# Weight staging phase: deeper staging ring, fewer second-pass loads, and scaling folded into the high/low split

A Trainium2 kernel in raw Bass, reviewed for correctness before it was run.

## The reference

~~~python
import jax, jax.numpy as jnp
from jax import lax
import numpy as np
D_MODEL = 1024
BATCH = 1
SEQ = 4096
DEPTH = 1
CHUNK = 64
D_MIX = D_MODEL
D_RWKV = D_MIX // 2
HEAD_DIM = 64
N_HEADS_RWKV = D_RWKV // HEAD_DIM
D_CONV = D_MIX - D_RWKV
CONV_WIDTH = 31
DECAY_LORA = 64
AAA_LORA = 64
MV_LORA = 32
N_SHIFT = 4 * D_RWKV + DECAY_LORA + AAA_LORA
N_IN = N_SHIFT + 3 * D_CONV
RMS_EPS = 1e-6
GN_EPS = 64e-5
LN_EPS = 1e-5
kernel_name = 'hybrid_rwkv7_conformer_conv_trunk'
def rmsnorm(x, g):
    xf = x.astype(jnp.float32)
    y = xf * lax.rsqrt(jnp.mean(xf * xf, axis=-1, keepdims=True) + RMS_EPS)
    return (y * g.astype(jnp.float32)).astype(x.dtype)
def layer_norm(x, g, b):
    xf = x.astype(jnp.float32)
    mu = jnp.mean(xf, axis=-1, keepdims=True)
    var = jnp.mean(jnp.square(xf - mu), axis=-1, keepdims=True)
    y = (xf - mu) * lax.rsqrt(var + LN_EPS) * g.astype(jnp.float32) + b.astype(jnp.float32)
    return y.astype(x.dtype)
def group_norm_heads(o, g, b):
    mu = jnp.mean(o, axis=-1, keepdims=True)
    var = jnp.mean(jnp.square(o - mu), axis=-1, keepdims=True)
    return (o - mu) * lax.rsqrt(var + GN_EPS) * g.astype(jnp.float32) + b.astype(jnp.float32)
def token_shift(p, mu):
    prev = jnp.pad(p, ((0, 0), (1, 0), (0, 0)))[:, :-1]
    return p + (prev - p) * mu
def split_heads(t):
    B, S, _ = t.shape
    return t.reshape(B, S, N_HEADS_RWKV, HEAD_DIM)
def wkv7_scan(r, w, k, v, kk, a):
    B, S, H, N = r.shape
    def step(state, inp):
        r_t, w_t, k_t, v_t, kk_t, a_t = inp
        sa = jnp.einsum('bhvk,bhk->bhv', state, -kk_t)
        state = (state * w_t[:, :, None, :]
                 + sa[..., None] * (kk_t * a_t)[:, :, None, :]
                 + v_t[..., None] * k_t[:, :, None, :])
        y = jnp.einsum('bhvk,bhk->bhv', state, r_t)
        return state, y
    xs = tuple(jnp.moveaxis(t.astype(jnp.float32), 1, 0) for t in (r, w, k, v, kk, a))
    s0 = jnp.zeros((B, H, N, N), jnp.float32)
    _, ys = lax.scan(step, s0, xs)
    return jnp.moveaxis(ys, 0, 1)
def causal_depthwise_conv(x, w, b):
    K, C = w.shape
    out = lax.conv_general_dilated(
        x, w[:, None, :].astype(x.dtype), window_strides=(1,), padding=[(K - 1, 0)],
        dimension_numbers=('NWC', 'WIO', 'NWC'), feature_group_count=C)
    return out + b
def setup_inputs(seed: int = 0) -> dict:
    key = jax.random.key(seed)
    ks = jax.random.split(key, 24)
    f32 = jnp.float32
    nrm = lambda k, shape, s: jax.random.normal(k, shape, f32) * s
    L, Lv = DEPTH, DEPTH - 1
    return {
        'x': nrm(ks[0], (BATCH, SEQ, D_MODEL), 1.0),
        'pre_g': 1.0 + nrm(ks[1], (L, D_MODEL), 0.05),
        'post_g': 1.0 + nrm(ks[2], (L, D_MODEL), 0.05),
        'w_in': nrm(ks[3], (L, D_MODEL, N_IN), D_MODEL ** -0.5),
        'mu_shift': jax.random.uniform(ks[4], (L, N_SHIFT), f32),
        'w0': jax.random.uniform(ks[5], (L, D_RWKV), f32, -5.0, 0.0),
        'w_up': nrm(ks[6], (L, DECAY_LORA, D_RWKV), 0.5 * DECAY_LORA ** -0.5),
        'a0': nrm(ks[7], (L, D_RWKV), 0.1),
        'a_up': nrm(ks[8], (L, AAA_LORA, D_RWKV), AAA_LORA ** -0.5),
        'v0': nrm(ks[9], (Lv, D_RWKV), 0.1),
        'v_down': nrm(ks[10], (Lv, D_RWKV, MV_LORA), D_RWKV ** -0.5),
        'v_up': nrm(ks[11], (Lv, MV_LORA, D_RWKV), MV_LORA ** -0.5),
        'k_k': 0.85 + nrm(ks[12], (L, D_RWKV), 0.05),
        'k_a': 1.0 + nrm(ks[13], (L, D_RWKV), 0.05),
        'r_k': nrm(ks[14], (L, N_HEADS_RWKV, HEAD_DIM), 0.1),
        'gn_g': 1.0 + nrm(ks[15], (L, D_RWKV), 0.05),
        'gn_b': nrm(ks[16], (L, D_RWKV), 0.01),
        'dw_w': nrm(ks[17], (L, CONV_WIDTH, D_CONV), CONV_WIDTH ** -0.5),
        'dw_b': nrm(ks[18], (L, D_CONV), 0.01),
        'ln_g': 1.0 + nrm(ks[19], (L, D_CONV), 0.05),
        'ln_b': nrm(ks[20], (L, D_CONV), 0.01),
        'w_out': nrm(ks[21], (L, D_MIX, D_MODEL), D_MIX ** -0.5),
    }
def reference(x, pre_g, post_g, w_in, mu_shift, w0, w_up, a0, a_up, v0, v_down, v_up,
              k_k, k_a, r_k, gn_g, gn_b, dw_w, dw_b, ln_g, ln_b, w_out):
    B, S, _ = x.shape
    H, N = N_HEADS_RWKV, HEAD_DIM
    v_first = None
    for l in range(DEPTH):
        h = rmsnorm(x, pre_g[l])
        p = h @ w_in[l]
        ps = token_shift(p[..., :N_SHIFT], mu_shift[l])
        r, k, v, z_r = (ps[..., i * D_RWKV:(i + 1) * D_RWKV] for i in range(4))
        wd = ps[..., 4 * D_RWKV:4 * D_RWKV + DECAY_LORA]
        ad = ps[..., 4 * D_RWKV + DECAY_LORA:]
        w_log = -jax.nn.softplus(-(w0[l] + jnp.tanh(wd) @ w_up[l])) - 0.5
        decay = jnp.exp(-jnp.exp(w_log.astype(jnp.float32)))
        a = jax.nn.sigmoid(a0[l] + ad @ a_up[l])
        if l == 0:
            v_first = v
        else:
            nu = jax.nn.sigmoid(v0[l - 1] + (v @ v_down[l - 1]) @ v_up[l - 1])
            v = v + (v_first - v) * nu
        kk = split_heads(k * k_k[l]).astype(jnp.float32)
        kk = kk * lax.rsqrt(jnp.maximum(jnp.sum(kk * kk, axis=-1, keepdims=True), 1e-24))
        k = k * (1.0 + (a - 1.0) * k_a[l])
        rh, kh, vh = split_heads(r), split_heads(k), split_heads(v)
        o = wkv7_scan(rh, split_heads(decay), kh, vh, kk, split_heads(a))
        o = group_norm_heads(o, gn_g[l].reshape(H, N), gn_b[l].reshape(H, N))
        o = o + jnp.sum(rh * kh * r_k[l], axis=-1, keepdims=True).astype(jnp.float32) * vh.astype(jnp.float32)
        y_rwkv = o.reshape(B, S, D_RWKV).astype(x.dtype) * jax.nn.silu(z_r)
        pc = p[..., N_SHIFT:]
        u, gt, z_c = (pc[..., i * D_CONV:(i + 1) * D_CONV] for i in range(3))
        c = causal_depthwise_conv(u * jax.nn.sigmoid(gt), dw_w[l], dw_b[l])
        c = layer_norm(c, ln_g[l], ln_b[l])
        y_conv = jax.nn.silu(c) * jax.nn.silu(z_c)
        out = jnp.concatenate([y_rwkv, y_conv], axis=-1) @ w_out[l]
        x = x + rmsnorm(out, post_g[l])
    return x
_drawn_inputs = setup_inputs
def setup_inputs(seed=0):
    import zlib
    import numpy as np
    out = dict(_drawn_inputs(seed))
    spreads = {}
    factors = {'w_up': 3.283, 'gn_b': 8.0, 'dw_b': 7.358, 'ln_b': 8.0}
    for name, (base, spread) in spreads.items():
        noise = np.random.default_rng([zlib.crc32(name.encode()), seed]).standard_normal(out[name].shape)
        drawn = base * np.exp(spread * noise) if base else spread * noise
        out[name] = __import__('jax').numpy.asarray(drawn.astype(out[name].dtype))
    for name, factor in factors.items():
        out[name] = (out[name] * factor).astype(out[name].dtype)
    return out
~~~

## The kernel before

This version passed the check below.

Parts that the change does not touch are left out, as marked.

~~~python
import math
from contextlib import ExitStack
import numpy as np
import concourse.bass as bass
from concourse import mybir
from concourse.alu_op_type import AluOpType as ALU
F32 = mybir.dt.float32
F32R = mybir.dt.float32r
F16 = mybir.dt.float16
I32 = mybir.dt.int32
ACT = mybir.ActivationFunctionType
AX = mybir.AxisListType.X
RMAX = bass.bass_isa.ReduceOp.max
P = 128
SEQ, D = 4096, 1024
DR = 512
DC = 512
NP = DR // P
HD = 64
NH = DR // HD
CH = 64
TAPS = 31
HALO = TAPS - 1
LORA = 64
NSH = 4 * DR + 2 * LORA
NU = NSH // P
NIN = NSH + 3 * DC
KB = D // P
TB = 512
NB = SEQ // TB
TT = 128
JT = TB // TT
RB = 256
NRB = SEQ // RB
RJ = RB // TT
NT = SEQ // TT
KAPPA = float(np.exp(-0.5))
H_SCALE = 1024.0
W_TOP = 16384.0
RMS_EPS, GN_EPS, LN_EPS = 1e-6, 64e-5, 1e-5
CREDIT = 1
LEVELS = (2, 4, 8, 16, 32)
def shape_constants():
    s = np.arange(P)[:, None]
    t = np.arange(P)[None, :]
    same = s // CH == t // CH
    tc = np.arange(CH)[None, :]
    parts = {
        "ident": s == t,
        "tri": same & (s <= t),
        "pair0": (t % 2 == 1) & (s == t - 1),
        "mask_r": s % CH <= tc,
        "mask_a": s % CH < tc,
        "heads": s // HD == t // HD,
        "sel2": s // HD == np.arange(2)[None, :],
        "mean": np.full((P, P), 1.0 / DC),
    }
    for b in LEVELS:
        parts[f"level{b}"] = (s // b % 2 == 1) & (tc // b == s // b // 2)
    place, at = {}, 0
    for name, a in parts.items():
        place[name] = (at, a.shape[1])
        at += a.shape[1]
    return np.concatenate([a.astype(np.float32) for a in parts.values()], axis=1), place
class Chain:
    def __init__(self, eng, sem):
        self.eng, self.sem, self.n = eng, sem, 0
    def mark(self, ins):
        ins.then_inc(self.sem, 1)
        self.n += 1
        return self.n
    def wait(self, n):
        self.eng.wait_ge(self.sem, n)
    def link(self, ins):
        self.wait(self.mark(ins))
    def restart(self):
        if self.n:
            self.wait(self.n)
            self.eng.sem_clear(self.sem)
        self.n = 0
def rsqrt_small(v, chain, x, y, t):
    chain.link(v.tensor_scalar(y.bitcast(I32), x.bitcast(I32), 1, None, ALU.logical_shift_right))
    chain.link(v.tensor_scalar(y.bitcast(I32), y.bitcast(I32), -1.0, float(0x5F3759DF), ALU.mult, ALU.add))
    for _ in range(3):
        chain.link(v.tensor_tensor(t, x, y, ALU.mult))
        chain.link(v.scalar_tensor_tensor(t, t, -0.5, y, ALU.mult, ALU.mult))
        chain.link(v.scalar_tensor_tensor(y, t, 1.5, y, ALU.add, ALU.mult))
def weights_phase(nc, w_in, pre_g, whi_r, wlo_r, whi_c, wlo_c, unscale):
    with ExitStack() as ctx:
        sb = lambda name, shape, dt=F32: ctx.enter_context(nc.sbuf_tensor(name, shape, dt))
        sem = lambda name: ctx.enter_context(nc.semaphore(name))
        wbuf = sb("w_stage", [P, 3, NIN])
        wmax = sb("w_max", [P, KB])
        gcol = sb("pre_g_col", [P, KB])
        m2 = sb("w_m2", [P, 2])
        m2a = sb("w_m2a", [P, 2])
        pw = sb("w_pow", [P, 4])
        gs = sb("pre_g_scaled", [P, KB])
        w_loaded = [sem(f"w_loaded{b}") for b in range(3)]
        g_loaded = sem("g_loaded")
        w_freed = sem("w_freed")
        w_ready = sem("w_scaled")
        hi_done = sem("w_hi_done")
        max_ready = sem("w_max_ready")
        max_all = sem("w_max_all")
        vch = sem("w_vchain")
        block = ctx.enter_context(nc.Block())
        @block.sync
        def _(sp):
            with nc.allow_non_contiguous_dma("64 columns of one number"):
                sp.dma_start(gcol[:], pre_g.rearrange("a (k p) -> p (a k)", p=P)).then_inc(g_loaded, 16)
            for n in range(2 * KB):
                if n >= 3:
                    sp.wait_ge(w_freed, n - 2)
                kb = n % KB
                sp.dma_start(wbuf[:, n % 3, :], w_in[0, kb * P:(kb + 1) * P, :]).then_inc(w_loaded[n % 3], 16)
        @block.gpsimd
        def _(pool):
            pool.wait_ge(max_ready, 1)
            nc.gpsimd.partition_all_reduce(m2a[:], m2[:], P, RMAX).then_inc(max_all, 1)
        @block.vector
        def _(v):
            ch = Chain(v, vch)
            for n in range(KB):
                v.wait_ge(w_loaded[n % 3], 16 * (n // 3 + 1))
                v.tensor_reduce(wmax[:, n:n + 1], wbuf[:, n % 3, :], AX, ALU.max,
                                apply_absolute_value=True).then_inc(w_freed, 1)
            v.wait_ge(w_freed, KB)
            ch.link(v.tensor_reduce(m2[:, 0:1], wmax[:], AX, ALU.max))
            v.wait_ge(g_loaded, 16)
            v.tensor_reduce(m2[:, 1:2], gcol[:], AX, ALU.max, apply_absolute_value=True).then_inc(max_ready, 1)
            v.wait_ge(max_all, 1)
            ch.link(v.tensor_scalar(pw[:, 0:1], m2a[:, 0:1], m2a[:, 1:2], 1e-30, ALU.mult, ALU.max))
            ch.link(v.tensor_scalar(pw[:, 1:2].bitcast(I32), pw[:, 0:1].bitcast(I32), 0x7F800000, None,
                                    ALU.bitwise_and))
            ch.link(v.reciprocal(pw[:, 2:3], pw[:, 1:2]))
            ch.link(v.tensor_scalar(pw[:, 3:4], pw[:, 2:3], W_TOP, None, ALU.mult))
            ch.link(v.tensor_scalar(gs[:], gcol[:], pw[:, 3:4], None, ALU.mult))
            ch.link(v.tensor_scalar(unscale, pw[:, 1:2], 1.0 / (W_TOP * H_SCALE), None, ALU.mult))
            for kb in range(KB):
                n = KB + kb
                v.wait_ge(w_loaded[n % 3], 16 * (n // 3 + 1))
                v.tensor_scalar(wbuf[:, n % 3, :], wbuf[:, n % 3, :], gs[:, kb:kb + 1], None,
                                ALU.mult).then_inc(w_ready, 1)
                v.wait_ge(hi_done, 2 * kb + 2)
                v.tensor_tensor(wlo_r[:, kb, :], wbuf[:, n % 3, 0:NSH], whi_r[:, kb, :], ALU.subtract)
                v.tensor_tensor(wlo_c[:, kb, :], wbuf[:, n % 3, NSH:NIN], whi_c[:, kb, :],
                                ALU.subtract).then_inc(w_freed, 1)
        @block.scalar
        def _(act):
            for kb in range(KB):
                n = KB + kb
                act.wait_ge(w_ready, kb + 1)
                act.activation(whi_r[:, kb, :], wbuf[:, n % 3, 0:NSH], ACT.Copy).then_inc(hi_done, 1)
                act.activation(whi_c[:, kb, :], wbuf[:, n % 3, NSH:NIN], ACT.Copy).then_inc(hi_done, 1)
UNIT_ORDER = [("gate", 0), ("value", 0)]
for _b in range(1, NP):
    UNIT_ORDER += [("gate", _b), ("value", _b), ("z", _b - 1)]
UNIT_ORDER += [("z", NP - 1)]
def conv_phase(nc, cst, x, dw_w, dw_b, ln_g, ln_b, whi, wlo, unscale, ht_dram, y_dram):
    with ExitStack() as ctx:
        sb = lambda name, shape, dt=F32: ctx.enter_context(nc.sbuf_tensor(name, shape, dt))
        ps = lambda name, shape, dt=F32: ctx.enter_context(nc.psum_tensor(name, shape, dt))
        sem = lambda name: ctx.enter_context(nc.semaphore(name))
        xt = sb("c_x", [P, JT, D])
        hh = sb("c_h_hi", [P, D], F16)
        hl = sb("c_h_lo", [P, D], F16)
        ht = sb("c_hT", [P, 2, KB, TB], F16)
        ident16 = sb("c_ident16", [P, P], F16)
        ss = sb("c_ss", [P, JT])
        rs = sb("c_rs", [P, JT])
        rt = sb("c_rt", [P, JT])
        G = sb("c_glu", [P, NP, HALO + TB])
        acc = sb("c_acc", [P, 2, NP, TB])
        odd = sb("c_acc_odd", [P, TB])
        sz = sb("c_silu_z", [P, 2, NP, TB])
        sq = sb("c_sq", [P, 2, TB])
        tn = sb("c_tanh_n", [P, 2, TB])
        wcv = sb("c_w", [P, NP, TAPS])
        cols = sb("c_cols", [P, 3, NP])
        half = sb("c_half", [P, 3])
        tp = [ps(f"c_tp{b}", [P, KB, P], F16) for b in range(2)]
        pj = [ps(f"c_pj{b}", [P, TB]) for b in range(2)]
        pz = [ps(f"c_pz{b}", [P, TB]) for b in range(2)]
        pmean, pvar = ps("c_mean", [P, TB]), ps("c_var", [P, TB])
        c_loaded = sem("c_const_loaded")
        x_loaded = sem("c_x_loaded")
        ss_ready = sem("c_ss_ready")
        rs_ready = sem("c_rs_ready")
        hi_ready = sem("c_hi_ready")
        lo_ready = sem("c_lo_ready")
        tp_filled, tp_drained = sem("c_tp_filled"), sem("c_tp_drained")
        ht_stored = sem("c_hT_stored")
        pj_filled = sem("c_pj_filled")
        gate_ready = sem("c_gate_ready")
        glu_ready = sem("c_glu_ready")
        tz_ready = sem("c_tz_ready")
        sz_ready = sem("c_sz_ready")
        acc_ready = sem("c_acc_ready")
        halo_kept = sem("c_halo_kept")
# ... lines 201 to 225 left out
        def _(sp):
# ... lines 227 to 230 left out
            with nc.allow_non_contiguous_dma("small constants"):
                for b in range(NP):
                    sp.dma_start(wcv[:, b, :], dw_w[0, :, b * P:(b + 1) * P].rearrange("t p -> p t")).then_inc(c_loaded, 16)
                for k, c in enumerate((dw_b, ln_g, ln_b)):
                    sp.dma_start(cols[:, k, :], c.rearrange("a (b p) -> p (a b)", p=P)).then_inc(c_loaded, 16)
            def first():
# ... lines 237 to 255 left out
        def _(act):
# ... lines 257 to 268 left out
            def parts(i):
                act.wait_ge(rs_ready, CREDIT + i + 1)
                for j in range(JT):
                    act.wait_ge(tp_filled, CREDIT + i * 8 + 2 * j)
                    if j:
                        act.wait_ge(lo_ready, CREDIT + i * JT + j)
                    act.activation(hh[:], xt[:, j, :], ACT.Copy, scale=rs[:, j:j + 1]).then_inc(hi_ready, 1)
                    if j == 0:
                        act.wait_ge(ht_stored, CREDIT + i * 32)
                        act.wait_ge(pj_filled, CREDIT + i * 12)
                    for part in range(2):
                        act.wait_ge(tp_filled, CREDIT + i * 8 + 2 * j + part + 1)
                        act.activation(ht[:, part, :, j * P:(j + 1) * P], tp[part][:], ACT.Copy).then_inc(tp_drained, 1)
            def first():
                squares(0)
# ... lines 284 to 291 left out
            def affine(i, buf):
                for q in range(NP):
                    a = acc[:, 1 - buf, q, :]
                    act.wait_ge(n_ready, CREDIT + (i - 1) * NP + q + 1)
                    act.activation(a, a, ACT.Identity, scale=cols[:, 1, q:q + 1], bias=cols[:, 2, q:q + 1]).then_inc(aff_ready, 1)
                for q in range(NP):
                    act.wait_ge(aff_ready, CREDIT + (i - 1) * NP + q + 1)
                    act.wait_ge(y_ready, CREDIT + ((i - 1) * NP + q - 1 if q else (i - 1) * NP))
                    act.activation(tn[:, q % 2, :], acc[:, 1 - buf, q, :], ACT.Tanh, scale=0.5).then_inc(tn_ready, 1)
            def step(i, buf, has_last, has_next):
                for kind, b in UNIT_ORDER:
                    if kind == "gate":
                        act.wait_ge(pj_filled, unit_filled(i, kind, b))
                        act.wait_ge(halo_kept, CREDIT + i * NP + b)
                        act.activation(G[:, b, HALO:], pj[0][:], ACT.Tanh, scale=half[:, 0:1]).then_inc(gate_ready, 1)
                        if b == 3 and has_last:
                            affine(i, buf)
                    if kind == "z":
                        act.wait_ge(pj_filled, unit_filled(i, kind, b))
                        act.activation(sz[:, buf, b, :], pz[b % 2][:], ACT.Tanh, scale=half[:, 0:1]).then_inc(tz_ready, 1)
                        if b == 0 and has_last:
                            variance(i, buf)
# ... lines 314 to 322 left out
        def _(v):
            ch = Chain(v, vch)
            ch.link(v.tensor_copy(ident16[:], cst("ident")))
            v.wait_ge(c_loaded, 16 * (NP + 3))
            ch.link(v.tensor_scalar(half[:, 0:1], unscale, 0.5, None, ALU.mult))
            ch.link(v.tensor_scalar(half[:, 1:2], unscale, 0.25, None, ALU.mult))
            ch.link(v.memset(half[:, 2:3], LN_EPS))
            v.tensor_scalar(wcv[:], wcv[:], half[:, 0:1], None, ALU.mult).then_inc(setup, 1)
            v.memset(G[:], 0.0).then_inc(setup, 1)
            v.wait_ge(setup, 2)
            ch.restart()
            def scales(i):
                v.wait_ge(ss_ready, CREDIT + i + 1)
                v.wait_ge(hi_ready, CREDIT + i * JT)
                ch.link(v.tensor_scalar(rt[:], ss[:], 1.0 / D, RMS_EPS, ALU.mult, ALU.add))
                rsqrt_small(v, ch, rt[:], rs[:], ss[:])
                v.tensor_scalar(rs[:], rs[:], H_SCALE, None, ALU.mult).then_inc(rs_ready, 1)
            def low(i, j):
                v.wait_ge(hi_ready, CREDIT + i * JT + j + 1)
                v.wait_ge(tp_filled, CREDIT + i * 8 + 2 * j)
                v.scalar_tensor_tensor(hl[:], xt[:, j, :], rs[:, j:j + 1], hh[:], ALU.mult,
                                       ALU.subtract).then_inc(lo_ready, 1)
            def first():
                scales(0)
# ... lines 347 to 349 left out
            def centre(i, buf):
                v.wait_ge(mean_filled, CREDIT + i)
                for q in range(NP):
                    a = acc[:, 1 - buf, q, :]
                    v.tensor_tensor(a, a, pmean[:], ALU.subtract).then_inc(cen_ready, 1)
            def normalise(i, buf):
                v.wait_ge(std_ready, CREDIT + i)
                ch.link(v.reciprocal(pvar[:], pvar[:]))
                for q in range(NP):
                    a = acc[:, 1 - buf, q, :]
                    v.wait_ge(sq_ready, CREDIT + (i - 1) * NP + q + 1)
                    v.tensor_tensor(a, a, pvar[:], ALU.mult).then_inc(n_ready, 1)
            def gated(i, buf):
                for q in range(NP):
                    v.wait_ge(tn_ready, CREDIT + (i - 1) * NP + q + 1)
                    tq, a = tn[:, q % 2, :], acc[:, 1 - buf, q, :]
                    ch.link(v.scalar_tensor_tensor(tq, tq, 1.0, a, ALU.add, ALU.mult))
                    v.scalar_tensor_tensor(a, tq, half[:, 1:2], sz[:, 1 - buf, q, :], ALU.mult, ALU.mult).then_inc(y_ready, 1)
            def step(i, buf, has_last, has_next):
                for b in range(NP):
                    g = G[:, b, HALO:]
                    v.wait_ge(pj_filled, unit_filled(i, "value", b))
                    v.wait_ge(gate_ready, CREDIT + i * NP + b + 1)
                    v.scalar_tensor_tensor(g, g, 1.0, pj[1][:], ALU.add, ALU.mult).then_inc(glu_ready, 1)
                    if b == 0 and has_last:
                        v.wait_ge(y_stored, CREDIT + (i - 1) * 16)
# ... lines 376 to 379 left out
                    marks = [ch.mark(v.tensor_scalar(a, G[:, b, 0:TB], wcv[:, b, 0:1], cols[:, 0, b:b + 1],
                                                     ALU.mult, ALU.add)),
                             ch.mark(v.tensor_scalar(odd[:], G[:, b, 1:1 + TB], wcv[:, b, 1:2], None, ALU.mult))]
                    for t in range(2, TAPS):
                        o = a if t % 2 == 0 else odd[:]
                        ch.wait(marks[t % 2])
                        marks[t % 2] = ch.mark(v.scalar_tensor_tensor(o, G[:, b, t:t + TB], wcv[:, b, t:t + 1], o,
                                                                      ALU.mult, ALU.add))
                        if b == NP - 1 and has_next and t % 4 == 1 and t // 4 - 1 < JT and t >= 5:
                            low(i + 1, t // 4 - 1)
                    ch.wait(max(marks))
                    v.tensor_tensor(a, a, odd[:], ALU.add).then_inc(acc_ready, 1)
                    v.wait_ge(acc_ready, CREDIT + i * NP + b + 1)
                    v.tensor_copy(G[:, b, 0:HALO], G[:, b, TB:TB + HALO]).then_inc(halo_kept, 1)
                    ch.restart()
                    if has_last:
                        (centre, normalise, gated, lambda *_: None)[b](i, buf)
                    v.wait_ge(tz_ready, CREDIT + i * NP + b + 1)
                    z = sz[:, buf, b, :]
                    v.scalar_tensor_tensor(z, z, 1.0, pz[b % 2][:], ALU.add, ALU.mult).then_inc(sz_ready, 1)
                ch.restart()
            def last(i, buf):
# ... lines 402 to 406 left out
        def _(pe):
            pe.wait_ge(setup, 2)
            def transposes(i):
                for j in range(JT):
                    for part, (ready, src) in enumerate(((hi_ready, hh), (lo_ready, hl))):
                        pe.wait_ge(ready, CREDIT + i * JT + j + 1)
                        pe.wait_ge(tp_drained, CREDIT + (i * 8 + 2 * j + part - 1 if j else i * 8))
# ... lines 414 to 441 left out
            def last(i, buf):
                mean(i, buf)
                variance(i)
            run(pe, step, lambda: transposes(0), last)
def project_steps(pe, out, whi, wlo, ht, unit):
    cols = slice(unit * P, (unit + 1) * P)
    for kb in range(KB):
        for n, (w, part) in enumerate(((whi, 0), (whi, 1), (wlo, 0))):
            yield pe.matmul(out, w[:, kb, cols], ht[part][:, kb, :], start=kb == 0 and n == 0,
                            stop=kb == KB - 1 and n == 2)
# ... lines 452 to 466 left out
USES = tile_uses()
ORDER = {name: n for n, (name, _) in enumerate(USES)}
RING = 6
PER_BANK = [len(USES[b::RING]) for b in range(RING)]
DRAINS = [sum(d for n, (_, d) in enumerate(USES) if n % RING == b) for b in range(RING)]
GROUP_NORM = ("norm0", "norm1", "norm2")
def fill_plan():
    shares = {"lora_w": 0, "lora_a": 0, "kk_sum": 12, "cum": 16, "kk_scale": 12, "bonus": 18, "bkT": 4, "avT": 5, "aa": 6,
              "ut": 5, "q": 1.5, "d": 1.5, "t": 1.5, "akv": 3, "x": 7, "rm": 4, "sy": 4, "norm": 30, "yT": 0}
    points = [name for name, _ in USES[:-1]] + list(GROUP_NORM) + [USES[-1][0]]
    kind = lambda name: name if name in shares else name.rstrip("0123456789_")
    return [(name, shares[kind(name)]) for name in points]
FILL = fill_plan()
LORA_AT = (NU - 1) // RJ
# ... lines 481 to 484 left out
def steps_due(j, name):
    total, share, by_then = len(units_of(j)) * 24, sum(w for _, w in FILL), 0
    for point, w in FILL:
        by_then += w
        if point == name:
            return math.ceil(total * by_then / share - 1e-9)
class Tile:
# ... lines 492 to 495 left out
    def before_fill(self, eng, name):
        n = ORDER[name]
        b = n % RING
        eng.wait_ge(self.drained_sems[b], CREDIT + self.count(DRAINS[b], sum(d for _, d in USES[b:n:RING])))
    def filled(self, ins, name):
        ins.then_inc(self.filled_sems[ORDER[name] % RING], 1)
# ... lines 502 to 506 left out
    def wait_drained(self, eng, name):
        n = ORDER[name]
        b = n % RING
        eng.wait_ge(self.drained_sems[b], CREDIT + self.count(DRAINS[b], sum(d for _, d in USES[b:n + 1:RING])))
def rwkv_phase(nc, cst, inp, whi, wlo, unscale, ht_dram, y_dram):
    with ExitStack() as ctx:
        sb = lambda name, shape, dt=F32: ctx.enter_context(nc.sbuf_tensor(name, shape, dt))
        ps = lambda name, shape, dt=F32: ctx.enter_context(nc.psum_tensor(name, shape, dt))
        sem = lambda name: ctx.enter_context(nc.semaphore(name))
# ... lines 516 to 523 left out
        W = sb("r_W", [P, NP * 2, CH + 1])
        Wi = sb("r_Winv", [P, NP * 2, CH])
        bonv = sb("r_bonus", [P, NP, TT])
        BK = sb("r_BK", [P, NP * 2, 2 * CH])
        RAV = sb("r_RAV", [P, NP * 2, 3 * CH])
        FB = sb("r_FB", [P, 2, NP, 4 * HD])
        AkT = sb("r_AkT", [P, 2, NH, CH])
        XA = sb("r_XA", [P, NH, 2 * HD])
        XG = sb("r_XG", [P, 2, NH, 2 * HD])
        LT = sb("r_LT", [P, NH, TT])
        U = sb("r_U", [P, NH, TT])
        UT = sb("r_UT", [P, NH, TT])
        Q = sb("r_Q", [P, NH, TT])
# ... lines 537 to 540 left out
        RM = sb("r_RM", [P, 2, NP, 2 * HD])
        S = sb("r_S", [P, NP, HD])
        Y = sb("r_Y", [P, NP, 2, HD])
# ... lines 544 to 598 left out
        def _(sp):
# ... lines 600 to 603 left out
            with nc.allow_non_contiguous_dma("small constants"):
                for k, name in enumerate(("a0", "k_k", "k_a", "r_k", "gn_g", "gn_b")):
                    src = inp[name].rearrange("a h d -> a (h d)") if name == "r_k" else inp[name]
                    sp.dma_start(vec[:, k, :], src.rearrange("a (b p) -> p (a b)", p=P)).then_inc(c_loaded, 16)
# ... lines 608 to 628 left out
        def _(act):
            ch = Chain(act, ech)
            def drain_unit(n, o):
                b, u = o % 2, unit_at(o)
                act.wait_ge(shifted, CREDIT + (n * NU + o - 1 if o else n * NU))
                act.activation(raw[:, b, 0:1], carry[:, u:u + 1], ACT.Copy)
                act.wait_ge(pj_filled[b], CREDIT + pj_count(n, o) + 1)
                act.activation(raw[:, b, 1:], pj[b][:], ACT.Copy, scale=unscale)
                act.activation(keep[:, b, :], pj[b][:], ACT.Copy, scale=mq[:, u:u + 1]).then_inc(pj_drained[b], 1)
            def lora_tanh(n):
                act.wait_ge(shifted, CREDIT + n * NU + LORA_AT + 1)
                act.activation(lora[0:LORA, :], lora[0:LORA, :], ACT.Tanh).then_inc(lora_ready, 1)
            def squares(i, j):
                for p in range(NP):
                    last = act.activation(sq[:, p, :], part(1, i, j)[:, p, :], ACT.Square, scale=vec[:, 1, p:p + 1])
                last.then_inc(sq_ready, 1)
            def tile(i, j, beside):
# ... lines 646 to 656 left out
                t.wait_drained(act, "lora_w")
                act.activation(lw[:], lw[:], ACT.Tanh, scale=0.5).then_inc(tw_ready, 1)
                t.wait_filled(act, "lora_a")
                for p in range(NP):
                    last = act.activation(la[:, p, :], heads4("lora_a")[:, p, :], ACT.Tanh, scale=0.5,
                                          bias=vec[:, 0, p:p + 1])
                    if p == 0:
                        act.wait_ge(tw_ready, CREDIT + t.count(1, 1))
                        act.activation(lw[:], lw[:], ACT.Copy, scale=-KAPPA / 2, bias=-KAPPA / 2).then_inc(ld_ready, 1)
                t.drained(last, "lora_a")
                t.wait_drained(act, "lora_a")
                for p in range(NP):
                    last = act.activation(t1[:, p, :], la[:, p, :], ACT.Identity, scale=vec[:, 2, p:p + 1],
                                          bias=omk[:, p:p + 1])
                last.then_inc(ta_ready, 1)
                act.wait_ge(ta_ready, CREDIT + t.count(2, 1))
                act.activation(la[:], la[:], ACT.Copy, scale=0.5, bias=0.5).then_inc(ta_ready, 1)
                act.activation(RAV[:, :, 2 * CH:].rearrange("p (a c) t -> p a c t", c=2),
                               part(2, i, j).rearrange("p a (c t) -> p a c t", c=2), ACT.Copy).then_inc(v_ready, 1)
                t.wait_filled(act, "cum")
                act.activation(W[:, :, 1:], chunks("cum"), ACT.Exp)
                t.drained(act.activation(Wi[:], chunks("cum"), ACT.Exp, scale=-1.0), "cum")
                act.activation(sz[:], part(3, i, j), ACT.Tanh, scale=0.5).then_inc(tz_ready, 1)
                hook("bonus")
                for c in range(2):
                    t.wait_filled(act, f"avT{c}")
                    t.drained(act.activation(by_pair(XG[CH:, c, :, HD:]),
                                             heads4(f"avT{c}")[CH:].rearrange("p a (g d) -> p a g d", g=2), ACT.Copy), f"avT{c}")
                for c in range(2):
                    t.wait_filled(act, f"bkT{c}")
                    src = heads4(f"bkT{c}").rearrange("p a (h d) -> p a h d", h=2)
                    t.drained(act.activation(FB[:, c].rearrange("p a (h d) -> p a h d", h=4)[:, :, 0:4:3, :], src,
                                             ACT.Copy), f"bkT{c}")
                for g in range(2):
                    last = act.activation(block_cols(UT, g, 1, 0), cst("ident").rearrange("p (n two) -> p two n", two=2)
                                          [:, 0].unsqueeze(1).unsqueeze(3).to_broadcast([P, 4, CH, 1]), ACT.Copy)
                last.then_inc(ui_ready, 1)
                hook("aa3")
                for g in range(2):
                    t.wait_filled(act, f"ut{g}")
                    t.drained(act.activation(U[:, 4 * g:4 * g + 4, :], heads4(f"ut{g}"), ACT.Copy), f"ut{g}")
                for b in LEVELS:
                    for g in range(2):
                        t.wait_filled(act, f"q{b}_{g}")
                        t.drained(act.activation(block_cols(Q, g, b, 1), zero[:, 0:1].unsqueeze(2).unsqueeze(3).to_broadcast(
                            [P, 4, CH // b, b]), ACT.Copy), f"q{b}_{g}")
                    hook(f"d{b}_0")
                    for g in range(2 if b != LEVELS[-1] else 0):
                        t.wait_filled(act, f"t{b}_{g}")
                        t.drained(act.activation(block_cols(U, g, b, 0), block_cols(heads4(f"t{b}_{g}"), 0, b, 0),
                                                 ACT.Copy), f"t{b}_{g}")
                t.wait_filled(act, "akv")
                t.drained(act.activation(XA[:, :, HD:], heads8("akv"), ACT.Copy), "akv")
                for g in range(2):
                    t.wait_filled(act, f"x{g}")
                    t.drained(act.activation(XG[0:CH, 0, 4 * g:4 * g + 4, :], heads4(f"x{g}")[0:CH], ACT.Copy), f"x{g}")
                hook("rm1")
                for c in range(2):
                    for g in range(2):
                        rows = slice((1 - g) * CH, (2 - g) * CH)
                        t.wait_filled(act, f"sy{c}_{g}")
                        t.drained(act.activation(Y[c * CH:(c + 1) * CH, :, g, :], heads8(f"sy{c}_{g}")[rows, 0:NP],
                                                 ACT.Copy), f"sy{c}_{g}")
                hook("sy1_1")
                act.wait_ge(yc_ready, CREDIT + t.count(1, 1))
# ... lines 722 to 731 left out
                for p in range(NP):
                    last = act.activation(yg[:, p, :], heads4("yT")[:, p, :], ACT.Identity, scale=vec[:, 4, p:p + 1],
                                          bias=vec[:, 5, p:p + 1])
                t.drained(last, "yT")
# ... lines 736 to 748 left out
        def _(v):
            ch = Chain(v, vch)
            MUL, ADD = ALU.mult, ALU.add
# ... lines 752 to 763 left out
            def tile(i, j, beside):
# ... lines 765 to 776 left out
                t.wait_filled(v, "kk_sum")
                m = ch.mark(v.tensor_scalar(rn[:, 0, :], flat("kk_sum")[:, 0:NH], 1e-24, None, ALU.max))
                kk_made = ch.mark(v.tensor_tensor(kk[:], k, bc(vec[:, 1, :], TT), MUL))
                ch.wait(m)
# ... lines 781 to 788 left out
                t.wait_drained(v, "cum")
                as8 = lambda a: a.rearrange("p a (c t) -> p (a c) t", c=2)
                t.wait_drained(v, "kk_scale")
                v.scalar_tensor_tensor(RAV[:, :, CH:2 * CH], as8(kk[:]), -1.0, W[:, :, 0:CH], MUL, MUL).then_inc(aw_ready, 1)
# ... lines 793 to 810 left out
                for n in range(4):
                    g, c = n // 2, n % 2
                    hs, chunk = slice(4 * g, 4 * g + 4), slice(c * CH, (c + 1) * CH)
                    t.wait_filled(v, f"aa{n}")
                    lt = ch.mark(v.tensor_tensor(LT[chunk, hs, chunk], heads4(f"aa{n}")[0:CH, :, CH:],
# ... lines 816 to 853 left out
                for c in range(2):
                    wc = W[:].rearrange("p (a c) t -> p a c t", c=2)[:, :, c, CH:]
                    for g in range(2):
                        rows = slice(g * HD, (g + 1) * HD)
                        t.wait_filled(v, f"sy{c}_{g}")
                        t.drained(v.tensor_tensor(S[rows], heads8(f"sy{c}_{g}")[rows, 0:NP],
# ... lines 860 to 862 left out
                y8 = Y[:].rearrange("p a h d -> p (a h) d")
                ch.link(v.tensor_reduce(rn[:, 0, :], y8, AX, ADD))
                v.scalar_tensor_tensor(y8, bc(rn[:, 0, :], HD), -1.0 / HD, y8, MUL, ADD).then_inc(yc_ready, 1)
                v.wait_ge(yq_ready, CREDIT + t.count(1, 1))
                ch.link(v.tensor_reduce(rn[:, 0, :], yg[:].rearrange("p a (h d) -> p (a h) d", h=2), AX, ADD))
                ch.link(v.tensor_scalar(rn[:, 0, :], rn[:, 0, :], 1.0 / HD, GN_EPS, MUL, ADD))
                hook("norm0")
# ... lines 870 to 884 left out
            ch.link(v.tensor_scalar(mq[:], mu[:], -1.0, 1.0, MUL, ADD))
            ch.link(v.tensor_scalar(vec[:, 2, :], vec[:, 2, :], 0.5, None, MUL))
            ch.link(v.tensor_scalar(omk[:], vec[:, 2, :], -1.0, 1.0, MUL, ADD))
            ch.link(v.tensor_scalar(vec[:, 0, :], vec[:, 0, :], 0.5, None, MUL))
            for p in range(NP):
                last = v.tensor_scalar(rk1[:, p, :], cst("heads"), vec[:, 3, p:p + 1], None, MUL)
            ch.link(last)
            v.tensor_scalar(mq[:], mq[:], unscale, None, MUL).then_inc(setup, 1)
            v.wait_ge(setup, 2)
            for o in range(NU):
# ... lines 895 to 903 left out
        def _(pe):
            ident = cst("ident")
            def unit_steps(n, o):
# ... lines 907 to 909 left out
                if o == 0:
                    pe.wait_ge(ht_loaded, n * 16 + 16)
                for k, last in enumerate(project_steps(pe, pj[b][:], whi, wlo, block_ht, u)):
                    if k == 23:
                        last.then_inc(pj_filled[b], 1)
# ... lines 915 to 1061 left out
STAGES = 4
DRAINED_CREDIT = 2
def out_phase(nc, x, w_out, post_g, y_dram, out):
    with ExitStack() as ctx:
        sb = lambda name, shape, dt=F32: ctx.enter_context(nc.sbuf_tensor(name, shape, dt))
        ps = lambda name, shape, dt=F32: ctx.enter_context(nc.psum_tensor(name, shape, dt))
        sem = lambda name: ctx.enter_context(nc.semaphore(name))
# ... lines 1069 to 1095 left out
        def _(sp):
# ... lines 1097 to 1105 left out
            for kb in range(KB):
                if kb >= STAGES:
                    sp.wait_ge(w_freed, kb - STAGES + 1)
                sp.dma_start(wst[:, kb % STAGES], w_out[0, kb * P:(kb + 1) * P, :]).then_inc(w_loaded[kb % STAGES], 16)
                if kb == 0:
                    load(0)
# ... lines 1112 to 1131 left out
        def _(act):
            def high(pair, t, u):
                act.wait_ge(y_loaded, pair * 16 + 16)
                if not (isinstance(t, int) and t == 0):
                    act.wait_ge(drained, DRAINED_CREDIT + t - 1)
                act.activation(yhi[:, u], tokens(pair, u), ACT.Copy).then_inc(y_hi, 1)
            for kb in range(KB):
                act.wait_ge(w_loaded[kb % STAGES], 16 * (kb // STAGES + 1))
                act.activation(whi[:, kb, :], wst[:, kb % STAGES], ACT.Copy).then_inc(w_hi, 1)
                if kb == 0:
                    high(0, 0, 0)
            act.wait_ge(setup, 1)
            def root(t, u):
# ... lines 1145 to 1147 left out
                act.wait_ge(squared, CREDIT + t + 1)
                act.activation(ss[:, 1:2], ss[:, 0:1], ACT.Sqrt, scale=1.0 / D, bias=eps[:]).then_inc(rooted, 1)
            with act.Fori(0, NT // 2 - 1) as pair:
                high(pair, pair * 2 + 1, 1)
# ... lines 1152 to 1158 left out
        def _(v):
            ch = Chain(v, vch)
            v.memset(eps[:], RMS_EPS).then_inc(setup, 1)
            def low(pair, t, u):
                v.wait_ge(y_hi, CREDIT + t + 1)
                v.tensor_tensor(ylo[:, u], tokens(pair, u), yhi[:, u].bitcast(F32), ALU.subtract).then_inc(y_lo, 1)
            for kb in range(KB):
                v.wait_ge(w_hi, kb + 1)
                v.tensor_tensor(wlo[:, kb, :], wst[:, kb % STAGES], whi[:, kb, :].bitcast(F32),
                                ALU.subtract).then_inc(w_freed, 1)
                if kb == 0:
                    low(0, 0, 0)
            v.wait_ge(g_loaded, 16)
            def finish(t, u):
# ... lines 1173 to 1184 left out
                for c in range(2):
                    cs = slice(c * 512, (c + 1) * 512)
                    v.tensor_tensor(ot[:, u, cs], ot[:, u, cs], xt[:, u, cs], ALU.add).then_inc(ready, 1)
            with v.Fori(0, NT // 2 - 1) as pair:
                low(pair, pair * 2 + 1, 1)
# ... lines 1190 to 1196 left out
        def _(pe):
            def product(t, u, first):
                pe.wait_ge(y_lo, CREDIT + t + 1)
                pe.wait_ge(drained, DRAINED_CREDIT + t - 1)
                for kb in range(KB):
                    if first:
                        pe.wait_ge(w_freed, kb + 1)
                    for c in range(2):
                        cs = slice(c * 512, (c + 1) * 512)
# ... lines 1206 to 1214 left out
def hybrid_kernel(nc, inp, consts, place, out):
    ht_dram = nc.dram_tensor("hT_blocks", [NRB, P, 2, KB, RB], F16, kind="Internal").ap()
    y_dram = nc.dram_tensor("mixed_T", [D, SEQ], F32, kind="Internal").ap()
    def shape_tile(ctx, names):
        width = sum(place[name][1] for name in names)
        ct = ctx.enter_context(nc.sbuf_tensor("shape_consts_" + names[-1], [P, width], F32))
        where, at = {}, 0
        with nc.semaphore("consts_loaded_" + names[-1]) as loaded, nc.Block() as block:
# ... lines 1223 to 1232 left out
    with ExitStack() as rw:
        unscale_t = rw.enter_context(nc.sbuf_tensor("unscale", [P, 1], F32))
        whi_r = rw.enter_context(nc.sbuf_tensor("w_rwkv_hi", [P, KB, NSH], F16))
        wlo_r = rw.enter_context(nc.sbuf_tensor("w_rwkv_lo", [P, KB, NSH], F16))
        with ExitStack() as cv:
            cst = shape_tile(cv, ["ident", "mean"])
            whi_c = cv.enter_context(nc.sbuf_tensor("w_conv_hi", [P, KB, 3 * DC], F16))
            wlo_c = cv.enter_context(nc.sbuf_tensor("w_conv_lo", [P, KB, 3 * DC], F16))
# ... lines 1241 to 1246 left out
_INS = ["x", "pre_g", "post_g", "w_in", "mu_shift", "w0", "w_up", "a0", "a_up", "k_k", "k_a", "r_k", "gn_g", "gn_b",
        "dw_w", "dw_b", "ln_g", "ln_b", "w_out"]
def kernel(**inputs):
# ... lines 1250 to 1253 left out
    for name in _INS:
        a = np.ascontiguousarray(inputs[name])
        arrays[f"in_{name}"] = a
        aps[name] = nc.dram_tensor(f"in_{name}", a.shape, mybir.dt.from_np(a.dtype), kind="ExternalInput").ap()
    consts, place = shape_constants()
    arrays["in_consts"] = consts
    cap = nc.dram_tensor("in_consts", consts.shape, F32, kind="ExternalInput").ap()
    out = nc.dram_tensor("out_x", [1, SEQ, D], F32, kind="ExternalOutput").ap()
# ... lines 1262 to 1265 left out
~~~

## The change

The weight phase reads `w_in` once to find its largest magnitude and then splits the scaled weights into fp16 high and low parts. With five staging slots instead of three, the last five blocks of the first pass stay in SBUF and are split from there, so only three blocks are loaded again. The separate scaling pass on the Vector engine goes away. ScalarE applies `gs` as its activation scale for the high part, and a `scalar_tensor_tensor` computes scaled weight minus high part for the low part.

~~~diff
--- before.py
+++ after.py
@@ -84,47 +84,51 @@
     for _ in range(3):
         chain.link(v.tensor_tensor(t, x, y, ALU.mult))
         chain.link(v.scalar_tensor_tensor(t, t, -0.5, y, ALU.mult, ALU.mult))
         chain.link(v.scalar_tensor_tensor(y, t, 1.5, y, ALU.add, ALU.mult))
+W_STAGES = 5
 def weights_phase(nc, w_in, pre_g, whi_r, wlo_r, whi_c, wlo_c, unscale):
     with ExitStack() as ctx:
         sb = lambda name, shape, dt=F32: ctx.enter_context(nc.sbuf_tensor(name, shape, dt))
         sem = lambda name: ctx.enter_context(nc.semaphore(name))
-        wbuf = sb("w_stage", [P, 3, NIN])
+        wbuf = sb("w_stage", [P, W_STAGES, NIN])
         wmax = sb("w_max", [P, KB])
         gcol = sb("pre_g_col", [P, KB])
         m2 = sb("w_m2", [P, 2])
         m2a = sb("w_m2a", [P, 2])
         pw = sb("w_pow", [P, 4])
         gs = sb("pre_g_scaled", [P, KB])
-        w_loaded = [sem(f"w_loaded{b}") for b in range(3)]
+        w_loaded = [sem(f"w_loaded{b}") for b in range(W_STAGES)]
         g_loaded = sem("g_loaded")
         w_freed = sem("w_freed")
-        w_ready = sem("w_scaled")
+        gs_ready = sem("w_scale_ready")
         hi_done = sem("w_hi_done")
         max_ready = sem("w_max_ready")
         max_all = sem("w_max_all")
         vch = sem("w_vchain")
+        loads = [(kb, kb % W_STAGES) for kb in range(KB)]
+        loads += [(kb, (kb + KB) % W_STAGES) for kb in range(KB - W_STAGES)]
+        splits = [(kb, kb % W_STAGES) for kb in range(KB - W_STAGES, KB)] + loads[KB:]
+        loads_of = lambda stage, upto: sum(st == stage for _, st in loads[:upto])
         block = ctx.enter_context(nc.Block())
         @block.sync
         def _(sp):
             with nc.allow_non_contiguous_dma("64 columns of one number"):
                 sp.dma_start(gcol[:], pre_g.rearrange("a (k p) -> p (a k)", p=P)).then_inc(g_loaded, 16)
-            for n in range(2 * KB):
-                if n >= 3:
-                    sp.wait_ge(w_freed, n - 2)
-                kb = n % KB
-                sp.dma_start(wbuf[:, n % 3, :], w_in[0, kb * P:(kb + 1) * P, :]).then_inc(w_loaded[n % 3], 16)
+            for n, (kb, stage) in enumerate(loads):
+                if n >= W_STAGES:
+                    sp.wait_ge(w_freed, n - W_STAGES + 1)
+                sp.dma_start(wbuf[:, stage, :], w_in[0, kb * P:(kb + 1) * P, :]).then_inc(w_loaded[stage], 16)
         @block.gpsimd
         def _(pool):
             pool.wait_ge(max_ready, 1)
             nc.gpsimd.partition_all_reduce(m2a[:], m2[:], P, RMAX).then_inc(max_all, 1)
         @block.vector
         def _(v):
             ch = Chain(v, vch)
             for n in range(KB):
-                v.wait_ge(w_loaded[n % 3], 16 * (n // 3 + 1))
-                v.tensor_reduce(wmax[:, n:n + 1], wbuf[:, n % 3, :], AX, ALU.max,
+                v.wait_ge(w_loaded[n % W_STAGES], 16 * loads_of(n % W_STAGES, n + 1))
+                v.tensor_reduce(wmax[:, n:n + 1], wbuf[:, n % W_STAGES, :], AX, ALU.max,
                                 apply_absolute_value=True).then_inc(w_freed, 1)
             v.wait_ge(w_freed, KB)
             ch.link(v.tensor_reduce(m2[:, 0:1], wmax[:], AX, ALU.max))
             v.wait_ge(g_loaded, 16)
@@ -134,26 +138,25 @@
             ch.link(v.tensor_scalar(pw[:, 1:2].bitcast(I32), pw[:, 0:1].bitcast(I32), 0x7F800000, None,
                                     ALU.bitwise_and))
             ch.link(v.reciprocal(pw[:, 2:3], pw[:, 1:2]))
             ch.link(v.tensor_scalar(pw[:, 3:4], pw[:, 2:3], W_TOP, None, ALU.mult))
-            ch.link(v.tensor_scalar(gs[:], gcol[:], pw[:, 3:4], None, ALU.mult))
+            v.tensor_scalar(gs[:], gcol[:], pw[:, 3:4], None, ALU.mult).then_inc(gs_ready, 1)
             ch.link(v.tensor_scalar(unscale, pw[:, 1:2], 1.0 / (W_TOP * H_SCALE), None, ALU.mult))
-            for kb in range(KB):
-                n = KB + kb
-                v.wait_ge(w_loaded[n % 3], 16 * (n // 3 + 1))
-                v.tensor_scalar(wbuf[:, n % 3, :], wbuf[:, n % 3, :], gs[:, kb:kb + 1], None,
-                                ALU.mult).then_inc(w_ready, 1)
-                v.wait_ge(hi_done, 2 * kb + 2)
-                v.tensor_tensor(wlo_r[:, kb, :], wbuf[:, n % 3, 0:NSH], whi_r[:, kb, :], ALU.subtract)
-                v.tensor_tensor(wlo_c[:, kb, :], wbuf[:, n % 3, NSH:NIN], whi_c[:, kb, :],
-                                ALU.subtract).then_inc(w_freed, 1)
+            for n, (kb, stage) in enumerate(splits):
+                v.wait_ge(hi_done, 2 * n + 2)
+                for lo, hi, cs in ((wlo_r, whi_r, slice(0, NSH)), (wlo_c, whi_c, slice(NSH, NIN))):
+                    last = v.scalar_tensor_tensor(lo[:, kb, :], wbuf[:, stage, cs], gs[:, kb:kb + 1], hi[:, kb, :],
+                                                  ALU.mult, ALU.subtract)
+                last.then_inc(w_freed, 1)
         @block.scalar
         def _(act):
-            for kb in range(KB):
-                n = KB + kb
-                act.wait_ge(w_ready, kb + 1)
-                act.activation(whi_r[:, kb, :], wbuf[:, n % 3, 0:NSH], ACT.Copy).then_inc(hi_done, 1)
-                act.activation(whi_c[:, kb, :], wbuf[:, n % 3, NSH:NIN], ACT.Copy).then_inc(hi_done, 1)
+            act.wait_ge(gs_ready, 1)
+            for n, (kb, stage) in enumerate(splits):
+                if n >= W_STAGES:
+                    act.wait_ge(w_loaded[stage], 16 * loads_of(stage, KB + n - W_STAGES + 1))
+                for hi, cs in ((whi_r, slice(0, NSH)), (whi_c, slice(NSH, NIN))):
+                    act.activation(hi[:, kb, :], wbuf[:, stage, cs], ACT.Copy,
+                                   scale=gs[:, kb:kb + 1]).then_inc(hi_done, 1)
 UNIT_ORDER = [("gate", 0), ("value", 0)]
 for _b in range(1, NP):
     UNIT_ORDER += [("gate", _b), ("value", _b), ("z", _b - 1)]
 UNIT_ORDER += [("z", NP - 1)]
~~~

## The check

The check is the build for the chip, then a run in the instruction-level simulator with its race detector on. The run must end, and the outputs must be finite and agree with the reference within bounds. The ways it can end:

A. it passes
B. a data race: two accesses to the same memory (SBUF, PSUM or DRAM) that nothing orders, a PSUM bank conflict among them
C. a semaphore race: a wait that different increments can meet, or an increment or clear that is not ordered with a wait and can change what the wait sees
D. deadlock or hang: instructions wait on each other for ever, whether the build finds the cycle, the simulator stops, or the run times out
E. NaN or inf turns up in an output or on the way
F. wrong values: finite, but they differ from the reference by more than the check allows
G. a read of memory that was never written or still holds another tile's data, or an access out of bounds
H. the build refuses the kernel: no space, an operand or instruction that the hardware rules do not allow, or a check of the builder such as low-precision accumulation
I. the chip stops the program with an error

## The review, before the run

**Schedule with numbers.** KB = 8 and W_STAGES = 5.
- `loads` places blocks 0..7 in stages 0,1,2,3,4,0,1,2. It then adds n=8 (block 0, stage 3), n=9 (block 1, stage 4) and n=10 (block 2, stage 0).
- `splits` is (3,3), (4,4), (5,0), (6,1), (7,2), (0,3), (1,4), (2,0).
- The indices agree: after the first pass, stages 3,4,0,1,2 hold blocks 3..7.

**Reuse of a staging slot (least trusted).** The loader's only guard is `sp.wait_ge(w_freed, n - W_STAGES + 1)`.
- `w_freed` rises once per reduce (values 1..8) and then once per split (values 9..16).
- For n=5,6,7 the wait is 1,2,3, meaning reduces 0,1,2 are done. Blocks 0,1,2 are not kept, so this is right.
- For n=8 the wait is 4, which only says that reduce 3 has finished reading stage 3. Stage 3 still holds block 3, which split 0 must read. The needed value is 9.
- For n=9 the wait is 5 where 10 is needed (block 4, stage 4). For n=10 it is 6 where 11 is needed (block 5, stage 0).
- The old formula was valid because every load had exactly one consumer. Now loads 3..7 have two, a reduce and a split.

**Does anything else order load 8 against split 0?**
- ScalarE does `act.wait_ge(gs_ready, 1)` and waits on `w_loaded` only `if n >= W_STAGES`. Splits 0..4 therefore have no wait on any later load.
- `gs_ready` follows the reduces. Their last wait on stage 3 is `w_loaded[3]` ≥ 16, which is load 3. The last reduce waits for load 7, which was issued before load 8.
- The first wait that covers load 8 is at split 5: 16 * loads_of(3, 9) = 32.
- The DMA write of `wbuf[:, 3, :]` is thus unordered with ScalarE's read `wbuf[:, stage, cs]` in split 0, and with the Vector read in its `scalar_tensor_tensor`. Stages 4 and 0 have the same hole.
- If the run continued, blocks 3,4,5 of `whi`/`wlo` would be built from rows of blocks 0,1,2, giving finite but wrong projections. The race detector should stop it earlier.

**Checked and found safe**
- `w_loaded` counts: reduces 5,6,7 wait for 32 on stages 0,1,2. Splits 5,6,7 wait for 32, 32 and 48. Two loads of one stage are never in flight on one semaphore, because the next is issued only after a reduce that waited for the previous one.
- `hi_done`: two increments per split, and the Vector engine waits 2n+2. That wait also carries ScalarE's `w_loaded` wait to the Vector read.
- `gs`: ScalarE waits `gs_ready`. The Vector engine's own read is ordered through `gs_ready` and `hi_done`.
- `unscale` is still linked on the chain.
- No deadlock: all loader waits are at most 6, and the eight reduces supply them.
- Space: `wbuf` is 5 * 3712 * 4 = 74,240 bytes per partition. The fp16 weights take 118,784 and the constants about 1 KiB, roughly 194 KB in all. The Trainium skill's SBUF page gives about 208 KiB usable, and the conv phase's own tiles are larger than `wbuf`.
- Operands: `ACT.Copy` with a per-partition `scale` is already used for `hh`. The same scaled-product-minus-high form is used for `hl`.
- Numerics: the low part removes fp16 rounding of the same fp32 product, so accuracy is unchanged.
- Coverage: `splits` visits every block once, so no weight slice is left unwritten.

Chances: A 2%, B 90%, C 2%, D 1%, E 0.5%, F 3.5%, G 0.5%, H 0.5%, I 0%.

Forecast: B

## The result

The version failed with a data race.

~~~text
RaceCondition: Single-core race (core 0)
READ(w_stage) without proper synchronization with prior op WRITE(w_stage) that updates w_loaded3 to 32, but this READ only waited on w_loaded3 >= 16. The prior op is SDMA packets on HWDGE queue of SP (qSPDynamicHW) engines 0,1,2,3,4,5,6,7,8,9,10,11,12,13,14,15 (#11 on engine 0).
Prior Instruction I-83 :  SP DMACopy wait:S[w_freed]>=4 out=[dt.float32@w_stage_set+11136:[[18560, 128], [1, 3712]]] in=[dt.float32@in_w_in_set:[[3712, 128], [1, 3712]]] queue=qSPDynamicHW mode=Copy oob_is_err=True cce_op=AluOpType.bypass single_packet=False ant_dge_precooked=True  update:S[w_loaded3]+=16
Current Instruction I-154 : ACT Activation wait:S[w_scale_ready]>=1 out=[dt.float16@w_rwkv_hi_set+6528:[[17408, 128], [1, 2176]]] in=[dt.float32@w_stage_set+11136:[[18560, 128], [1, 2176]], 0, dt.float32@pre_g_scaled_set+3:[[8, 128], [1, 1]], 0] func=ActivationFunctionType.Copy  update:S[w_hi_done]++1
~~~

## The repair

A later version passed the same check. Against the failing version:

~~~diff
--- before.py
+++ after.py
@@ -110,19 +110,19 @@
         splits = [(kb, kb % W_STAGES) for kb in range(KB - W_STAGES, KB)] + loads[KB:]
         loads_of = lambda stage, upto: sum(st == stage for _, st in loads[:upto])
         block = ctx.enter_context(nc.Block())
         @block.sync
         def _(sp):
             with nc.allow_non_contiguous_dma("64 columns of one number"):
                 sp.dma_start(gcol[:], pre_g.rearrange("a (k p) -> p (a k)", p=P)).then_inc(g_loaded, 16)
             for n, (kb, stage) in enumerate(loads):
                 if n >= W_STAGES:
-                    sp.wait_ge(w_freed, n - W_STAGES + 1)
+                    sp.wait_ge(w_freed, n - W_STAGES + 1 if n < KB else n + 1)
                 sp.dma_start(wbuf[:, stage, :], w_in[0, kb * P:(kb + 1) * P, :]).then_inc(w_loaded[stage], 16)
         @block.gpsimd
         def _(pool):
             pool.wait_ge(max_ready, 1)
             nc.gpsimd.partition_all_reduce(m2a[:], m2[:], P, RMAX).then_inc(max_all, 1)
         @block.vector
         def _(v):
             ch = Chain(v, vch)
             for n in range(KB):
~~~

## Why

**The fault.** The ring went from a pure first-in, first-out ring to one whose last five first-pass blocks are kept for a second reader. The loader's wait kept the old form, `sp.wait_ge(w_freed, n - W_STAGES + 1)`. That formula assumes each load has one releasing consumer, so that the n-th increment of `w_freed` frees the n-th load.

In the version before, every load did have one releasing consumer. A first-pass load was reduced, and a second-pass load was split. In the changed version, loads 3 to 7 are each read in two passes, with a release in each: first by `tensor_reduce`, then by ScalarE and the Vector engine in `splits`.

**The counts.** `w_freed` takes 1 to 8 from the eight reduces and 9 to 16 from the eight splits. Three loads follow the first pass:

- n=8: block 0 into stage 3, waits 4, needs 9 (after split 0, block 3).
- n=9: block 1 into stage 4, waits 5, needs 10 (after split 1, block 4).
- n=10: block 2 into stage 0, waits 6, needs 11 (after split 2, block 5).

**The message, read back.** `w_stage` rows hold 5 × 3712 = 18560 elements, and 11136 = 3 × 3712 is stage 3. The write waits for `w_freed` ≥ 4 and reads `in_w_in_set` from its start, so it is load n=8, block 0.

The read goes to `w_rwkv_hi_set+6528`, which is 3 × 2176, and takes `pre_g_scaled_set+3`. It is therefore split 0, block 3, the `whi_r` half.

Its own wait is only `w_scale_ready` ≥ 1, because splits 0 to 4 skip the `w_loaded` wait under `if n >= W_STAGES`. What it knows of stage 3 comes through the Vector engine's reduces, which waited for `w_loaded3` ≥ 16. The write that takes it to 32 is ordered after reduce 3, but nothing orders it with this read. The checker met the write first and the read second, which is the harmful order: block 0 replacing block 3.

**Why a longer ScalarE wait is not the answer.** Waiting for 32 before split 0 would make the read follow the overwrite, and block 3 would be lost for certain. The ordering has to be placed on the loader.

**The repair.** The only changed line makes the wait `n - W_STAGES + 1 if n < KB else n + 1`, which gives 9, 10 and 11 for the three reloads. The split's increment is on the last Vector `scalar_tensor_tensor`. That operation waited for `hi_done` at 2n+2, and both operations of the split run on one in-order engine. So the increment comes after every read of the slot by either engine. This cures the fault, because the reload now cannot be issued until the kept block is used up.

No cycle arises, since splits 0 to 4 need no reload and split 5 is the first to wait for one. First-pass loads n=5 to 7 keep waits 1 to 3, which were right because blocks 0 to 2 are not kept.

**Not involved.** The folded scale, the `gs_ready` semaphore, the fused low part, the `loads_of` counts and the order of `splits` are untouched by the repair, and the later version passed.

**Not settled.** The run stopped at the first conflict. The same hole in stages 4 and 0, and against the Vector engine's read, follows from the code but was not reported. How many wrong values would have reached the output was not run.

## On a chip

It can do harm on a chip: the reload can overwrite a kept block before or while ScalarE and the Vector engine read it, giving finite but wrong fp16 weights for blocks 3 to 5, with an extent that depends on timing. This rests on the code, where no semaphore orders the two, and on the Trainium skill's "Trainium Architecture — The Big Picture", which says engines synchronise only through semaphores and that unsynchronised access to the same memory is a real hazard. No chip run is shown.

## The review in hindsight

The review was right. The deciding step was numbering the increments of `w_freed` over both passes and comparing each reload's wait with the increment of the slot's last reader: "For n=8 the wait is 4", with "The needed value is 9". The repair uses exactly 9, 10 and 11.

It then looked for a second ordering path and closed it through `if n >= W_STAGES` and split 5's wait for 32. That is why the hole counted as a race rather than a loose formula.

One sentence is stronger than its support: "blocks 3,4,5 of `whi`/`wlo` would be built from rows of blocks 0,1,2". Which bytes are replaced depends on when each reload lands, and the high and low parts could even see different data. The tool message shows only the block 0 write ahead of the block 3 read.

## What to carry to other kernels

When a ring of buffers starts keeping some entries for a second reader, recount the release semaphore: a wait of the form n − slots + 1 assumes that every load has exactly one releasing consumer and that the releases come in load order. List each reuse of a slot with the increment made by its last reader, and compare that number with the wait. Put the missing order on the overwriting side; making the reader wait for the later load would only guarantee that it reads the wrong data.
